# A change to a kernel

A Trainium2 kernel in Tile. Each change is traced through the code before it is run; then its result is given, and at the end why.

## The inputs

From the reference program:

~~~python
D_MODEL = 2048
BATCH = 1
SEQ = 512
DEPTH = 1
MLA_HEADS = 8
MLA_Q_RANK = 512
MLA_KV_RANK = 256
MLA_NOPE_DIM = 128
MLA_ROPE_DIM = 64
MLA_QK_DIM = MLA_NOPE_DIM + MLA_ROPE_DIM
MLA_V_DIM = 128
MLA_WIDTH = MLA_HEADS * MLA_V_DIM
ROPE_THETA = 10000.0
Q_BLOCK = 128
NEG_INF = -1e30
GLA_HEADS = 4
GLA_VALUE_DIM = D_MODEL // 2
GLA_KEY_DIM = GLA_VALUE_DIM // 2
GLA_HEAD_K = GLA_KEY_DIM // GLA_HEADS
GLA_HEAD_V = GLA_VALUE_DIM // GLA_HEADS
GLA_GATE_RANK = 16
GLA_GATE_TAU = 16.0
GLA_CHUNK = 64
MIX_WIDTH = MLA_WIDTH + GLA_VALUE_DIM
IN_SPLITS = (MLA_Q_RANK, MLA_KV_RANK, MLA_ROPE_DIM,
             GLA_KEY_DIM, GLA_KEY_DIM, GLA_VALUE_DIM, GLA_GATE_RANK, GLA_VALUE_DIM)
IN_COLS = sum(IN_SPLITS)
D_FF = -(-8 * D_MODEL // (3 * 256)) * 256
N_MOD = 6
RMS_EPS = 1e-6
kernel_name = "hybrid_mla_gla_sandwich_adaln_block"
_drawn_inputs = setup_inputs
def setup_inputs(seed: int = 0) -> dict:
    key = jax.random.key(seed)
    ks = jax.random.split(key, 24)
    f32 = jnp.float32
    L = DEPTH
    def nrm(k, shape, scale):
        return jax.random.normal(k, shape, f32) * scale
    def gain(k, shape):
        return 1.0 + 0.02 * jax.random.normal(k, shape, f32)
    offsets = jax.random.randint(ks[2], (BATCH, 1), 0, 4096, dtype=jnp.int32)
    positions = offsets + jnp.arange(SEQ, dtype=jnp.int32)[None, :]
    return {
        'x': nrm(ks[0], (BATCH, SEQ, D_MODEL), 1.0),
        'c': nrm(ks[1], (BATCH, D_MODEL), 1.0),
        'positions': positions,
        'w_ada': nrm(ks[3], (L, D_MODEL, N_MOD * D_MODEL), D_MODEL ** -0.5),
        'b_ada': nrm(ks[4], (L, N_MOD * D_MODEL), 0.01),
        'g_pre_mix': gain(ks[5], (L, D_MODEL)),
        'g_post_mix': gain(ks[6], (L, D_MODEL)),
        'w_in': nrm(ks[7], (L, D_MODEL, IN_COLS), D_MODEL ** -0.5),
        'g_q': gain(ks[8], (L, MLA_Q_RANK)),
        'w_uq': nrm(ks[9], (L, MLA_Q_RANK, MLA_HEADS * MLA_QK_DIM), MLA_Q_RANK ** -0.5),
        'g_kv': gain(ks[10], (L, MLA_KV_RANK)),
        'w_uk': nrm(ks[11], (L, MLA_KV_RANK, MLA_HEADS * MLA_NOPE_DIM), MLA_KV_RANK ** -0.5),
        'w_uv': nrm(ks[12], (L, MLA_KV_RANK, MLA_HEADS * MLA_V_DIM), MLA_KV_RANK ** -0.5),
        'w_gate_up': nrm(ks[13], (L, GLA_GATE_RANK, GLA_KEY_DIM), GLA_GATE_RANK ** -0.5),
        'b_gate': nrm(ks[14], (L, GLA_KEY_DIM), 0.1),
        'g_gla': gain(ks[15], (L, GLA_HEAD_V)),
        'w_out': nrm(ks[16], (L, MIX_WIDTH, D_MODEL), MIX_WIDTH ** -0.5),
        'g_pre_ffn': gain(ks[17], (L, D_MODEL)),
        'g_post_ffn': gain(ks[18], (L, D_MODEL)),
        'w_ffn_gate': nrm(ks[19], (L, D_MODEL, D_FF), D_MODEL ** -0.5),
        'w_ffn_up': nrm(ks[20], (L, D_MODEL, D_FF), D_MODEL ** -0.5),
        'w_ffn_down': nrm(ks[21], (L, D_FF, D_MODEL), D_FF ** -0.5),
    }
def setup_inputs(seed=0):
    import zlib
    import numpy as np
    out = dict(_drawn_inputs(seed))
    spreads = {}
    factors = {'g_pre_mix': 3.062,
     'g_post_mix': 5.035,
     'g_q': 8.0,
     'g_kv': 8.0,
     'g_gla': 16.941,
     'g_pre_ffn': 13.057,
     'g_post_ffn': 21.781}
    for name, (base, spread) in spreads.items():
        noise = np.random.default_rng([zlib.crc32(name.encode()), seed]).standard_normal(out[name].shape)
        drawn = base * np.exp(spread * noise) if base else spread * noise
        out[name] = __import__('jax').numpy.asarray(drawn.astype(out[name].dtype))
    for name, factor in factors.items():
        out[name] = (out[name] * factor).astype(out[name].dtype)
    return out
~~~

## The kernel

This version passes the check below.

~~~python
import itertools
import math
from contextlib import ExitStack, contextmanager
import numpy as np
import concourse.bass as bass
import concourse.tile as tile
from concourse import mybir
from concourse._compat import with_exitstack
F32 = mybir.dt.float32
F32R = mybir.dt.float32r
I32 = mybir.dt.int32
AF = mybir.ActivationFunctionType
ALU = mybir.AluOpType
AX = mybir.AxisListType
PSUM = bass.MemoryType.PSUM
DRAM = bass.MemoryType.DRAM
P = 128
S = 512
D = 2048
KT = D // P
DFF = 5632
NT = S // P
EPS = 1e-6
MAGIC = 12582912.0
N_T2 = 73
NBLK = DFF // 256
PRO = 6
ATT_SCALE = 192.0 ** -0.5
GLA_SCALE = 128.0 ** -0.5
ORDER = [[(k, b) for k in range(4) for b in range(4)], [(k, b) for b in range(4) for k in range(4)]]
INV2PI = []
_rest = 1.0 / (2.0 * math.pi)
for _ in range(4):
    _e = math.floor(math.log2(abs(_rest)))
    _q = 2.0 ** (_e - 11)
    _c = round(_rest / _q) * _q
    INV2PI.append(_c)
    _rest -= _c
C_BADA, C_GPRE, C_GPOST, C_GPREF, C_GPOSTF, C_GQ, C_GKV, C_GGLA = 0, 96, 112, 128, 144, 160, 164, 166
N_COLS = 168
K_ID, K_MASK, K_U, K_PQ, K_PD, K_DD, K_TRI, K_FREQ = 0, 128, 256, 384, 512, 640, 768, 896
N_CST = 897
def shape_constants():
    cst = np.zeros((P, N_CST), np.float32)
    i = np.arange(P)
    row, col = i[:, None], i[None, :]
    cst[:, K_ID:K_ID + P] = row == col
    cst[:, K_MASK:K_MASK + P] = np.where(col <= row, 0.0, -1e30)
    cst[:, K_U:K_U + P] = np.where((row <= col) & (row // 64 == col // 64), 1.0 / 16.0, 0.0)
    cst[:, K_PQ:K_PQ + P] = row == (col ^ 32)
    cst[:, K_PD:K_PD + P] = (row - 64) == ((col % 64) ^ 32)
    cst[:, K_DD:K_DD + P] = (row - 64) == (col % 64)
    cst[:, K_TRI:K_TRI + P] = row <= col
    freq = np.array([1.0, 0.7498942017555237, 0.5623413324356079, 0.4216965138912201, 0.3162277638912201, 0.23713736236095428, 0.17782793939113617, 0.1333521455526352, 0.10000000149011612, 0.07498941570520401, 0.05623412877321243, 0.04216964915394783, 0.03162277862429619, 0.0237137358635664, 0.017782794311642647, 0.01333521492779255, 0.009999999776482582, 0.007498942315578461, 0.005623413249850273, 0.0042169648222625256, 0.003162277862429619, 0.0023713738191872835, 0.0017782794311642647, 0.0013335214462131262, 0.0010000000474974513, 0.0007498941849917173, 0.000562341301701963, 0.00042169648804701865, 0.0003162277862429619, 0.0002373713848291114, 0.00017782794020604342, 0.0001333521504420787], np.float32)
    cst[:, K_FREQ] = freq[i % 32]
    sel = np.zeros((P, 2, 4, P), np.float32)
    for b in range(4):
        hit = row == 32 * b + col % 32
        sel[:, 0, b] = hit
        sel[:, 1, b] = np.where(hit, np.where(col % 64 < 32, -1.0, 1.0), 0.0)
    return cst, sel.reshape(P, 1024)
@with_exitstack
def block_kernel(ctx, tc, x, c, pos, w_ada, cols, w_g1, w_kqvr, w_uq, w_uk, w_uv, wg17,
                 w_out, w_fg, w_fu, w_fd, w_fl, cst, sel, out):
    nc = tc.nc
    ep = ctx.enter_context
    cp = ep(tc.tile_pool(name="cp", bufs=1))
    sp = ep(tc.tile_pool(name="sp", bufs=N_T2))
    wp = ep(tc.tile_pool(name="wp", bufs=4))
    sm = ep(tc.tile_pool(name="sm", bufs=8))
    pp = ep(tc.tile_pool(name="pp", bufs=4, space=PSUM))
    dp = ep(tc.tile_pool(name="dp", bufs=1, space=DRAM))
    V, A, T = nc.vector, nc.scalar, nc.tensor
    dma = nc.sync.dma_start
    dma2 = nc.gpsimd.dma_start
    uid = [0]
    last_act = [None]
    def nm(s):
        uid[0] += 1
        return f"{s}_{uid[0]}"
    @contextmanager
    def in_order():
        n0 = len(nc.cur_bb.bb.instructions)
        yield
        prev = None
        for i in nc.cur_bb.bb.instructions[n0:]:
            if i.engine == mybir.EngineType.PE:
                if prev is not None:
                    tc.add_manual_dep(i, prev.name, mybir.DependencyInfo(
                        mybir.DependencyClass.NoSync, mybir.DependencyReason.DATA), reason="in order")
                prev = i
    def t2(dt=F32, n=512):
        return sp.tile([P, n], dt, tag="t2k", name=nm("t"))
    def bank(g):
        return pp.tile([P, 512], F32, tag="ps" + g, name=nm("ps"), bufs=4)
    def small(n, tag, bufs=8):
        return sm.tile([P, n], F32, tag=tag, name=nm(tag), bufs=bufs)
    crow = wp.tile([P, D], F32, tag="wr", name="crow")
    nc.scalar.dma_start(out=crow[0:1, :], in_=c)
    cs = cp.tile([P, N_CST], F32, name="cs")
    dma2(out=cs[:, :P], in_=cst[:, :P])
    pc = cp.tile([P, N_COLS], F32, name="pc")
    dma2(out=pc, in_=cols)
    xt_ = [[t2() for _ in range(4)] for _ in range(NT)]
    for t in range(NT):
        for n in range(4):
            dma(out=xt_[t][n], in_=x[t, :, n * 512:(n + 1) * 512])
    cB = wp.tile([P, D], F32, tag="wr", name="cB")
    ones = cp.tile([P, P], F32, name="ones")
    V.memset(ones, 1.0)
    bias = cp.tile([P, 4], F32, name="bias")
    V.memset(bias[:, 0:1], math.pi / 2)
    V.memset(bias[:, 1:2], 1.0)
    halfpi_b, one_b = bias[:, 0:1], bias[:, 1:2]
    ident = cs[:, K_ID:K_ID + P]
    dmask = cs[:, K_MASK:K_MASK + P]
    U = cs[:, K_U:K_U + P]
    for n in range(4):
        cn = crow[0:1, n * 512:(n + 1) * 512]
        A.activation(cn, cn, AF.Silu)
    A.activation(bias[0:1, 2:3], crow[0:1, D - 1:D], AF.Sqrt, scale=0.0)
    for n in range(4):
        ps = bank("A")
        T.matmul(ps, lhsT=ones[0:1, :], rhs=crow[0:1, n * 512:(n + 1) * 512], start=True, stop=True)
        V.tensor_copy(out=cB[:, n * 512:(n + 1) * 512], in_=ps)
    def rsqrt(src, n, w=1):
        v, y, b = small(w, "rv"), small(w, "ry"), small(w, "rb")
        V.tensor_scalar(v, src, 1.0 / n, EPS, op0=ALU.mult, op1=ALU.add)
        last_act[0] = A.activation(y, v, AF.Sqrt)
        V.reciprocal(y, y)
        V.scalar_tensor_tensor(out=b, in0=v, scalar=-0.5, in1=y, op0=ALU.mult, op1=ALU.mult)
        V.tensor_tensor(out=b, in0=b, in1=y, op=ALU.mult)
        V.scalar_tensor_tensor(out=y, in0=b, scalar=1.5, in1=y, op0=ALU.add, op1=ALU.mult)
        return y
    def token_sums(sqs, n, add=True):
        while add and len(sqs) > 1:
            V.tensor_tensor(out=sqs[0], in0=sqs[0], in1=sqs[1], op=ALU.add)
            sqs = sqs[2:] + sqs[:1]
        ps = bank("B")
        for t in range(NT):
            for i, sq in enumerate(sqs):
                T.matmul(ps[:, t:t + 1], lhsT=sq[:, t * P:(t + 1) * P], rhs=ones[:, 0:1],
                         start=(i == 0), stop=(i == len(sqs) - 1))
        r = rsqrt(ps[:, 0:NT], n, NT)
        return diagonals([r[:, t:t + 1] for t in range(NT)])
    def diagonals(columns):
        dg = t2()
        for k, col in enumerate(columns):
            V.tensor_scalar(dg[:, k * P:(k + 1) * P], ident, col, None, op0=ALU.mult)
        return dg
    def spread(dg):
        ps, row = bank("B"), t2()
        T.matmul(ps, lhsT=ones, rhs=dg, start=True, stop=True)
        A.copy(out=row, in_=ps)
        return row
    def token_rows(sqs, n):
        return spread(token_sums(sqs, n))
    def load_split(src, nkt, ncol):
        raw = wp.tile([P, 2048], F32, tag="wr", name=nm("wr"))
        dma(out=raw[:, :nkt * ncol], in_=src)
        per = 1024 // ncol if ncol <= 1024 else 1
        parts = []
        for k0 in range(0, nkt, per):
            n = min(per, nkt - k0) * ncol
            r = raw[:, k0 * ncol:k0 * ncol + n]
            hi = wp.tile([P, 1024], F32R, tag="wh", name=nm("hi"), bufs=8)
            lo = wp.tile([P, 1024], F32R, tag="wh", name=nm("lo"), bufs=8)
            A.copy(out=hi[:, :n], in_=r)
            V.tensor_tensor(out=lo[:, :n], in0=r, in1=hi[:, :n], op=ALU.subtract)
            for k in range(min(per, nkt - k0)):
                parts.append((hi[:, k * ncol:(k + 1) * ncol], lo[:, k * ncol:(k + 1) * ncol]))
        return parts
    def split(src, hi, lo):
        V.tensor_copy(out=hi, in_=src)
        V.tensor_tensor(out=lo, in0=src, in1=hi, op=ALU.subtract)
    def mm3(ps, lh, rh, start, stop):
        (a, b), (c_, d_) = lh, rh
        T.matmul(ps, lhsT=a, rhs=c_, start=start, stop=False)
        T.matmul(ps, lhsT=a, rhs=d_, start=False, stop=False)
        T.matmul(ps, lhsT=b, rhs=c_, start=False, stop=stop)
    def cut(pair, a, n):
        return pair[0][:, a:a + n], pair[1][:, a:a + n]
    adac = cp.tile([P, 96], F32, name="adac")
    def ada(j):
        raw = wp.tile([P, 2048], F32, tag="wr", name=nm("wr"))
        dma(out=raw, in_=w_ada[j])
        V.tensor_tensor_reduce(out=raw, in0=raw, in1=cB, scale=1.0, scalar=0.0,
                               op0=ALU.mult, op1=ALU.add, accum_out=adac[:, j:j + 1])
    b1 = cp.tile([P, 32], F32, name="b1")
    V.tensor_scalar(b1[:, 0:16], pc[:, 16:32], 1.0, None, op0=ALU.add)
    V.tensor_scalar(b1[:, 16:32], pc[:, 64:80], 1.0, None, op0=ALU.add)
    scol = cp.tile([P, 32], F32, name="scol")
    shcol = cp.tile([P, 32], F32, name="shcol")
    ggcol = cp.tile([P, 32], F32, name="ggcol")
    def mod_cols(i, j0, n):
        o, s = 48 * i, slice(16 * i + j0, 16 * i + j0 + n)
        g = pc[:, (C_GPRE, C_GPREF)[i] + j0:(C_GPRE, C_GPREF)[i] + j0 + n]
        V.tensor_tensor(out=scol[:, s], in0=adac[:, o + 16 + j0:o + 16 + j0 + n], in1=b1[:, s], op=ALU.add)
        V.tensor_tensor(out=scol[:, s], in0=scol[:, s], in1=g, op=ALU.mult)
        V.tensor_tensor(out=shcol[:, s], in0=adac[:, o + j0:o + j0 + n], in1=pc[:, o + j0:o + j0 + n], op=ALU.add)
    def gate_rows(i, rows):
        o = 48 * i + 32
        s = slice(16 * i, 16 * i + 16)
        gp = (C_GPOST, C_GPOSTF)[i]
        V.tensor_tensor(out=ggcol[:, s], in0=adac[:, o:o + 16], in1=pc[:, o:o + 16], op=ALU.add)
        V.tensor_tensor(out=ggcol[:, s], in0=ggcol[:, s], in1=pc[:, gp:gp + 16], op=ALU.mult)
        ps, rowd = bank("B"), dp.tile([16, P], F32, name=f"gg{i}")
        T.transpose(ps[:16, :P], ggcol[:, s], ident)
        r16 = t2(F32, P)
        V.tensor_copy(out=r16[:16, :], in_=ps[:16, :P])
        dma2(out=rowd, in_=r16[:16, :])
        flat = rowd.rearrange("a b -> (a b)").unsqueeze(0)
        for n in range(4):
            dma2(out=rows[n], in_=flat[:, n * 512:(n + 1) * 512].partition_broadcast(P))
        return rows
    xs, sq = small(16, "xs16", 1), [t2(), t2()]
    for t in range(NT):
        for n in range(4):
            acc, xx = xs[:, 4 * t + n:4 * t + n + 1], xt_[t][n]
            if t == NT - 1:
                V.tensor_tensor_reduce(out=sq[1], in0=xx, in1=xx, scale=1.0, scalar=0.0,
                                       op0=ALU.mult, op1=ALU.add, accum_out=acc)
            else:
                A.activation(sq[0], xx, AF.Square, accum_out=acc)
    v = small(NT, "v4", 1)
    V.tensor_reduce(out=v, in_=xs.rearrange("p (t n) -> p t n", n=4), axis=AX.X, op=ALU.add)
    v = rsqrt(v, D, NT)
    dgx = []
    for t in range(NT):
        dg = t2(F32, P)
        behind = V.tensor_scalar(dg, ident, v[:, t:t + 1], None, op0=ALU.mult)
        dgx.append(dg)
    xn = []
    def normalise(n):
        for _ in range(n):
            k, ps, t_ = len(xn), bank("B"), t2()
            for t in range(NT):
                T.matmul(ps[:, t * P:(t + 1) * P], lhsT=xt_[t][k // 4][:, (k % 4) * P:(k % 4 + 1) * P], rhs=dgx[t],
                         start=True, stop=True)
            A.copy(out=t_, in_=ps)
            xn.append(t_)
    hT = []
    def modulate(k):
        ada(16 + k)
        ada(k)
        mod_cols(0, k, 1)
        h, hi, lo = t2(), t2(F32R), t2(F32R)
        A.activation(hi, xn[k], AF.Identity, scale=scol[:, k:k + 1], bias=shcol[:, k:k + 1])
        A.activation(h, xn[k], AF.Identity, scale=scol[:, k:k + 1], bias=shcol[:, k:k + 1])
        V.tensor_tensor(out=lo, in0=h, in1=hi, op=ALU.subtract)
        hT.append((hi, lo))
    def evict(pss):
        res = []
        for i, ps in enumerate(pss):
            t = t2()
            (A.copy if i % 2 else V.tensor_copy)(out=t, in_=ps)
            res.append(t)
        return res
    def spill(tiles, name):
        res = []
        for t in tiles:
            d = dp.tile([P, 512], F32, name=nm(name))
            dma2(out=d, in_=t)
            res.append(d)
        return res
    def fetch(d):
        t = t2()
        dma2(out=t, in_=d)
        return t
    def g1_sweep(k0, k1, ahead, w=None):
        pss = [bank("A") for _ in range(4)] + [bank("B") for _ in range(3)]
        for k in range(k0, k1):
            if k % 2 == 0 and k > 0:
                w = load_split(w_g1[k // 2], 2, 896)
            if len(hT) < min(KT, k + 1 + ahead):
                modulate(len(hT))
            if k0 == 0:
                normalise(k + 2)
            for b in range(7):
                mm3(pss[b], cut(w[k % 2], b * P, P), hT[k], k == k0, k == k1 - 1)
        return pss
    def two_sweep(c0, q0, q1, token_major, ahead):
        pss = [bank("A") for _ in range(4)] + [bank("B") for _ in range(4)]
        for kq in range(q0, q1):
            for half in range(2):
                w = load_split(w_kqvr[c0 + half, kq], 4, 512)
                for k in range(ahead[2 * (kq - q0) + half]):
                    modulate(len(hT))
                for k in range(4):
                    for b in range(4):
                        first, last = kq == q0 and k == 0, kq == q1 - 1 and k == 3
                        if token_major:
                            mm3(pss[4 * half + b], cut(hT[4 * kq + k], b * P, P), w[k], first, last)
                        else:
                            mm3(pss[4 * half + b], cut(w[k], b * P, P), hT[4 * kq + k], first, last)
        return pss
    def add_up(pss, parts):
        for ps, t in zip(pss, parts):
            V.tensor_tensor(out=t, in0=ps, in1=t, op=ALU.add)
    with tc.issue_after(behind.ins), tc.issue_after(last_act[0].ins):
        normalise(1)
        modulate(0)
        w = load_split(w_g1[0], 2, 896)
        normalise(1)
        g1 = evict(g1_sweep(0, 4, 0, w))
    qk = evict(two_sweep(0, 0, 2, False, (2, 1, 1, 0)))
    vp = evict(two_sweep(2, 0, 2, True, (1, 1, 1, 2)))
    dma(out=cs[:, P:], in_=cst[:, P:])
    selt = [t2(), t2()]
    for which in range(2):
        dma2(out=selt[which], in_=sel[:, which * 512:(which + 1) * 512])
    pi = t2(I32, P)
    for b in range(4):
        dma2(out=pi[32 * b:32 * b + 32, :], in_=pos[b:b + 1].partition_broadcast(32))
    rt = [t2(F32, P) for _ in range(5)]
    ang, al, tt, fr, acc = rt
    ah = t2(F32R, P)
    V.tensor_copy(out=ang, in_=pi)
    V.tensor_scalar(ang, ang, cs[:, K_FREQ:K_FREQ + 1], None, op0=ALU.mult)
    V.tensor_copy(out=ah, in_=ang)
    V.tensor_tensor(out=al, in0=ang, in1=ah, op=ALU.subtract)
    V.tensor_tensor(out=ang, in0=ang, in1=al, op=ALU.subtract)
    def frac(dst, t):
        V.tensor_scalar(fr, t, MAGIC, None, op0=ALU.add)
        V.scalar_tensor_tensor(out=dst, in0=fr, scalar=-MAGIC, in1=t, op0=ALU.add, op1=ALU.subtract)
    first = True
    for part in (ang, al):
        for ci, cc in enumerate(INV2PI):
            V.tensor_scalar(tt, part, cc, None, op0=ALU.mult)
            frac(tt, tt)
            if ci == 0:
                frac(tt, tt)
                V.tensor_scalar(tt, tt, -1.0, None, op0=ALU.mult)
            if first:
                V.tensor_copy(out=acc, in_=tt)
            else:
                V.tensor_tensor(out=acc, in0=acc, in1=tt, op=ALU.add)
            first = False
    frac(acc, acc)
    V.scalar_tensor_tensor(out=tt, in0=acc, scalar=-1.0, in1=acc, op0=ALU.mult, op1=ALU.max)
    A.activation(al, acc, AF.Sin, scale=6.283185)
    A.activation(ang, tt, AF.Sin, scale=-6.283185, bias=halfpi_b)
    add_up(g1_sweep(4, KT, 8), g1)
    tabs = []
    for which, src in ((0, ang), (1, al)):
        ps = bank("B")
        for b in range(4):
            T.matmul(ps[:, b * P:(b + 1) * P], lhsT=selt[which][:, b * P:(b + 1) * P],
                     rhs=src, start=True, stop=True)
        t = t2()
        A.copy(out=t, in_=ps)
        tabs.append(t)
    cosT, sinT = tabs
    cq, akr = g1[:6], g1[6]
    def split_new(t):
        hi, lo = t2(F32R), t2(F32R)
        split(t, hi, lo)
        return hi, lo
    def lowrank(tiles, n, g0):
        sqs = [t2() for _ in tiles]
        for t, sq in zip(tiles, sqs):
            A.activation(sq, t, AF.Square)
        r = token_rows(sqs, n)
        for i, t in enumerate(tiles):
            V.scalar_tensor_tensor(out=t, in0=t, scalar=pc[:, g0 + i:g0 + i + 1], in1=r, op0=ALU.mult, op1=ALU.mult)
    def ada_rest():
        for o in (32, 64, 48, 80):
            for i in range(16):
                ada(o + i)
                if o + i == 63:
                    mod_cols(1, 0, 16)
                yield
        while True:
            yield
    more = ada_rest()
    vd, rd = [], []
    def fill_qk():
        for half in range(2):
            pss = [bank("A") for _ in range(4)]
            for kq in (2, 3):
                w = load_split(w_kqvr[half, kq], 4, 512)
                for _ in range(4):
                    next(more)
                for k, b in ORDER[kq == 3]:
                    mm3(pss[b], cut(w[k], b * P, P), hT[4 * kq + k], kq + k == 2, kq + k == 6)
                if kq == 3:
                    add_up(pss, qk[4 * half:4 * half + 4])
                    qk[4 * half:4 * half + 4] = spill(qk[4 * half:4 * half + 4], "qk")
                yield
    def fill_vr():
        for ci in range(4):
            pss = [bank("A") for _ in range(4)]
            k0 = 2 if ci < 2 else 0
            for kq in range(k0, 4):
                w = load_split(w_kqvr[2 + ci, kq], 4, 512)
                for _ in range(3):
                    next(more)
                for k, b in ORDER[kq == 3]:
                    first, last = kq == k0 and k == 0, kq + k == 6
                    if ci < 2:
                        mm3(pss[b], cut(hT[4 * kq + k], b * P, P), w[k], first, last)
                    else:
                        mm3(pss[b], cut(w[k], b * P, P), hT[4 * kq + k], first, last)
                if kq == 3:
                    if ci < 2:
                        add_up(pss, vp[4 * ci:4 * ci + 4])
                        vd.append(spill(vp[4 * ci:4 * ci + 4], "v"))
                    else:
                        for ps in pss:
                            t = t2()
                            A.activation(t, ps, AF.Silu)
                            rd.extend(spill([t], "r"))
                yield
    mixd = [None] * 16
    og = [[None] * 4 for _ in range(NT)]
    mixm = [None] * 8
    def fill_out():
        todo = [(n, q) for n in range(4) for q in range(2)]
        ahead = load_split(w_out[0, 0], 4, 512)
        for i, (n, q) in enumerate(todo):
            w = ahead
            if i < 7:
                ahead = load_split(w_out[todo[i + 1]], 4, 512)
            for _ in range(1 + q):
                next(more)
            if q == 0:
                pss = [bank("A") for _ in range(NT)]
            for t in range(NT):
                for k in range(4):
                    mm3(pss[t], cut(mixm[4 * q + k], t * P, P), w[k], q + k == 0, q + k == 4)
                if q == 1:
                    o = t2()
                    (A.copy if t % 2 else V.tensor_copy)(out=o, in_=pss[t])
                    og[t][n] = spill([o], "og")[0]
                yield
    fills = itertools.chain(fill_qk(), fill_vr())
    fill = lambda: next(fills, None)
    lowrank(cq[4:], 256, C_GKV)
    fill()
    lowrank(cq[:4], 512, C_GQ)
    fill()
    ckv = [split_new(t) for t in cq[4:]]
    def rope(dst, raw_ps, swp_ps):
        V.tensor_tensor(out=dst, in0=raw_ps, in1=cosT, op=ALU.mult)
        s = t2()
        V.tensor_tensor(out=s, in0=swp_ps, in1=sinT, op=ALU.mult)
        V.tensor_tensor(out=dst, in0=dst, in1=s, op=ALU.add)
    krope = t2()
    ps1, ps2 = bank("B"), bank("B")
    T.matmul(ps1, lhsT=cs[:, K_DD:K_DD + P], rhs=akr, start=True, stop=True)
    T.matmul(ps2, lhsT=cs[:, K_PD:K_PD + P], rhs=akr, start=True, stop=True)
    rope(krope, ps1, ps2)
    a17 = t2()
    V.memset(a17[0:32, :], 1.0)
    V.tensor_copy(out=a17[0:16, :], in_=akr[0:16, :])
    cqn = [split_new(t) for t in cq[:4]]
    def v_half(half):
        w = load_split(w_uv[half], 2, 512)
        pss = [bank("B") for _ in range(4)]
        for k in range(2):
            for b in range(4):
                mm3(pss[b], cut(ckv[k], b * P, P), w[k], k == 0, k == 1)
        return evict(pss)
    def mla_proj(p):
        w = load_split(w_uq[p], 4, 384)
        pss = [bank("B") for _ in range(3)]
        for k in range(4):
            for b in range(3):
                mm3(pss[b], cut(w[k], b * P, P), cqn[k], k == 0, k == 3)
        qraw = t2()
        A.copy(out=qraw, in_=pss[2])
        qn = evict(pss[:2])
        sw = bank("B")
        T.matmul(sw, lhsT=cs[:, K_PQ:K_PQ + P], rhs=qraw, start=True, stop=True)
        qr = t2()
        rope(qr, qraw, sw)
        w = load_split(w_uk[p], 2, 256)
        pss = [bank("B") for _ in range(2)]
        for k in range(2):
            for b in range(2):
                mm3(pss[b], cut(w[k], b * P, P), ckv[k], k == 0, k == 1)
        return qn, qr, evict(pss)
    def scores(pj, h, i):
        qn, qr, kn = pj
        hh = h % 2
        rows = slice(64 * hh, 64 * hh + 64)
        W = (i + 1) * P
        qs = slice(i * P, (i + 1) * P)
        sc = bank("B")
        T.matmul(sc[:, :W], lhsT=qn[hh][:, qs], rhs=kn[hh][:, :W], start=True, stop=False)
        T.matmul(sc[:, :W], lhsT=qr[rows, qs], rhs=krope[rows, :W], start=False, stop=True)
        V.tensor_tensor(out=sc[:, qs], in0=sc[:, qs], in1=dmask, op=ALU.add)
        mx = small(1, "mx")
        V.tensor_reduce(out=mx, in_=sc[:, :W], axis=AX.X, op=ALU.max)
        V.tensor_scalar(mx, mx, -ATT_SCALE, None, op0=ALU.mult)
        pr = t2()
        sumc = small(1, "sum")
        A.activation(pr[:, :W], sc[:, :W], AF.Exp, scale=ATT_SCALE, bias=mx, accum_out=sumc)
        rc = small(1, "rc")
        V.reciprocal(rc, sumc)
        V.tensor_scalar(pr[:, :W], pr[:, :W], rc, None, op0=ALU.mult)
        return pr
    heads = {}
    def values(pr, vh, h, i):
        W = (i + 1) * P
        qs = slice(i * P, (i + 1) * P)
        pt = bank("B")
        for j in range(i + 1):
            T.transpose(pt[:, j * P:(j + 1) * P], pr[:, j * P:(j + 1) * P], ident)
        pT = t2()
        A.copy(out=pT[:, :W], in_=pt[:, :W])
        if i == 0:
            heads[h] = bank("B")
        po = heads[h]
        for j in range(i + 1):
            T.matmul(po[:, qs], lhsT=vh[j][:, (h % 4) * P:(h % 4 + 1) * P], rhs=pT[:, j * P:(j + 1) * P],
                     start=(j == 0), stop=(j == i))
        if i == NT - 1:
            o = t2()
            A.copy(out=o, in_=po)
            if h < 6:
                mixd[h] = spill([o], "mix")[0]
            else:
                mixm[h] = split_new(o)
    la, attz, gm = [], [], []
    def gla_gates():
        wg = t2()
        dma2(out=wg[:17, :], in_=wg17)
        gpre, gexp = [], []
        for t in range(NT):
            ps = bank("B")
            T.matmul(ps, lhsT=a17[0:17, t * P:(t + 1) * P], rhs=wg[:17, :], start=True, stop=True)
            g = t2()
            A.copy(out=g, in_=ps)
            gpre.append(g)
            e = t2()
            V.scalar_tensor_tensor(out=e, in0=g, scalar=-1.0, in1=g, op0=ALU.mult, op1=ALU.min)
            gexp.append(e)
        for e in gexp:
            A.activation(e, e, AF.Exp)
        for e in gexp:
            A.activation(e, e, AF.Ln, bias=one_b)
        for g, e in zip(gpre, gexp):
            V.scalar_tensor_tensor(out=g, in0=g, scalar=0.0, in1=e, op0=ALU.min, op1=ALU.subtract)
            la.append(g)
        gm.append(t2(I32))
        for t in range(NT):
            V.tensor_copy(out=gm[0][:, t * P:(t + 1) * P], in_=cs[:, K_TRI:K_TRI + P])
        for i in range(2):
            z = t2()
            V.memset(z, 0.0)
            attz.append(z)
    pend = []
    LOOK = 2
    def attend(pj, vh, h, i):
        pend.append((scores(pj, h, i), vh, h, i))
        if len(pend) > LOOK:
            values(*pend.pop(0))
    vg = []
    def gla_head(g):
        q_, k_ = fetch(qk[g]), fetch(qk[4 + g])
        if g % 2 == 0:
            vg[:] = [fetch(d) for d in vd[g // 2]]
        vt = list(vg)
        vo = (g % 2) * 256
        yield
        bc = bank("B")
        for t in range(NT):
            T.matmul(bc[:, t * P:(t + 1) * P], lhsT=la[t][:, g * P:(g + 1) * P], rhs=U, start=True, stop=True)
        e1, e2, e3 = t2(), t2(), t2()
        last = small(8, "last")
        bcv = bc.rearrange("p (n c) -> p n c", c=64)
        V.tensor_copy(out=last, in_=bcv[:, :, 63])
        A.activation(e1, bc, AF.Exp)
        A.activation(e2, bc, AF.Exp, scale=-1.0)
        V.tensor_tensor(out=e3.rearrange("p (n c) -> p n c", c=64), in0=bcv,
                        in1=last.unsqueeze(2).to_broadcast([P, 8, 64]), op=ALU.subtract)
        A.activation(e3, e3, AF.Exp, scale=-1.0)
        dec = small(8, "dec")
        A.activation(dec, last, AF.Exp)
        V.scalar_tensor_tensor(out=e1, in0=q_, scalar=GLA_SCALE, in1=e1, op0=ALU.mult, op1=ALU.mult)
        V.tensor_tensor(out=e2, in0=k_, in1=e2, op=ALU.mult)
        V.tensor_tensor(out=e3, in0=k_, in1=e3, op=ALU.mult)
        ev, od = dec[:, 0:8:2], dec[:, 1:8:2]
        f1, f2, dd = facs[g % 2] + [small(4, "dd")]
        V.tensor_copy(out=f1[:, 1:8:2], in_=ev)
        V.tensor_copy(out=f2[:, 0:8:2], in_=od)
        V.tensor_tensor(out=dd, in0=ev, in1=od, op=ALU.mult)
        e1x, e3x = t2(), t2()
        for dst, src, f in ((e3x, e3, f2), (e1x, e1, f1)):
            V.tensor_tensor(out=dst.rearrange("p (n c) -> p n c", c=64), in0=src.rearrange("p (n c) -> p n c", c=64),
                            in1=f.unsqueeze(2).to_broadcast([P, 8, 64]), op=ALU.mult)
        yield
        at = bank("B")
        for t in range(NT):
            s, s0, s1 = slice(t * P, (t + 1) * P), slice(t * P, t * P + 64), slice(t * P + 64, (t + 1) * P)
            T.matmul(at[:, s], lhsT=e2[:, s], rhs=e1[:, s], start=True, stop=True)
            T.matmul(at[0:64, s1], lhsT=e3[:, s0], rhs=e1[:, s1], start=True, stop=True)
        az = attz[g % 2]
        V.copy_predicated(out=az, mask=gm[0], data=at)
        kd = bank("B")
        for t in range(3):
            s = slice(t * P, (t + 1) * P)
            T.transpose(kd[:, s], e3x[:, s], ident)
        kdT = t2()
        A.copy(out=kdT[:, :3 * P], in_=kd[:, :3 * P])
        yield
        st, ds = [t2(), t2()], [bank("B"), bank("B")]
        half = lambda x, t: x[t // 2][:, (t % 2) * 256:(t % 2) * 256 + 256]
        for t in range(3):
            T.matmul(half(ds, t), lhsT=kdT[:, t * P:(t + 1) * P], rhs=vt[t][:, vo:vo + 256], start=True, stop=True)
        for t in range(3):
            if t == 0:
                V.tensor_copy(out=half(st, 0), in_=half(ds, 0))
            else:
                V.scalar_tensor_tensor(out=half(st, t), in0=half(st, t - 1), scalar=dd[:, t:t + 1], in1=half(ds, t),
                                       op0=ALU.mult, op1=ALU.add)
        yield
        rg = [fetch(rd[2 * g + b]) for b in range(2)]
        po = [bank("B"), bank("B")]
        sqs = [t2(), t2()]
        for b in range(2):
            vs = slice(vo + b * P, vo + (b + 1) * P)
            for t in range(NT):
                T.matmul(po[b][:, t * P:(t + 1) * P], lhsT=vt[t][:, vs], rhs=az[:, t * P:(t + 1) * P],
                         start=(t == 0), stop=False)
            for t in range(3):
                T.matmul(po[b][:, (t + 1) * P:(t + 2) * P], lhsT=half(st, t)[:, b * P:(b + 1) * P],
                         rhs=e1x[:, (t + 1) * P:(t + 2) * P], start=False, stop=(t == 2))
            A.activation(sqs[b], po[b], AF.Square)
            yield
        dg = token_sums(sqs, 256, False)
        yield
        r = spread(dg)
        for b in range(2):
            o = t2()
            V.scalar_tensor_tensor(out=o, in0=po[b], scalar=pc[:, C_GGLA + b:C_GGLA + b + 1], in1=r,
                                   op0=ALU.mult, op1=ALU.mult)
            V.tensor_tensor(out=o, in0=o, in1=rg[b], op=ALU.mult)
            mixg[2 * g + b] = o
    mixg = [None] * 8
    facs = [[cp.tile([P, 8], F32, name=nm("fac")) for _ in range(2)] for _ in range(2)]
    for f in facs[0] + facs[1]:
        V.memset(f, 1.0)
    gens = [gla_head(g) for g in range(4)]
    for p in range(4):
        if p % 2 == 0:
            vh = v_half(p // 2)
            if p == 0:
                fill()
        pj = mla_proj(p)
        if p == 0:
            fill()
        for u in range(8):
            attend(pj, vh, 2 * p + u // 4, u % 4)
            if u % 3 == 1:
                fill()
            if p == 3 and u in (0, 3):
                for h in range(u, u + 3):
                    mixm[h] = split_new(fetch(mixd[h]))
            if p == 3 and u == 2:
                gla_gates()
            if p == 3 and u == 5:
                next(gens[0])
                next(gens[0])
    while pend:
        values(*pend.pop(0))
    for _ in fills:
        pass
    chunks = fill_out()
    ggm = gate_rows(0, [t2() for _ in range(4)])
    with in_order():
        for slot in range(18):
            for g in range(4):
                step = slot - 4 * g
                if 0 <= step < 6:
                    next(gens[g], None)
                    next(chunks)
                    if step in (0, 3):
                        next(chunks)
                if step == -3:
                    next(gens[g])
                    next(gens[g])
        for _ in chunks:
            pass
    x1d = [dp.tile([P, D], F32, name=f"x1d{t}") for t in range(NT)]
    mixg = [split_new(o) for o in mixg]
    osum = cp.tile([P, 16], F32, name="osum")
    def second_norm(t):
        v = small(1, "v1")
        V.tensor_reduce(out=v, in_=osum[:, 4 * t:4 * t + 4], axis=AX.X, op=ALU.add)
        v = rsqrt(v, D)
        xs = small(4, "xs")
        xt = wp.tile([P, 2048], F32, tag="wr", name=nm("wr"))
        dma(out=xt, in_=x[t])
        for n in range(4):
            xs_ = xt[:, n * 512:(n + 1) * 512]
            V.scalar_tensor_tensor(out=og[t][n], in0=og[t][n], scalar=v, in1=xs_, op0=ALU.mult, op1=ALU.add)
            dma2(out=x1d[t][:, n * 512:(n + 1) * 512], in_=og[t][n])
            A.activation(xs_, og[t][n], AF.Square, accum_out=xs[:, n:n + 1])
        v2 = small(1, "v2")
        V.tensor_reduce(out=v2, in_=xs, axis=AX.X, op=ALU.add)
        v2 = rsqrt(v2, D)
        yield
        for n in range(4):
            y = t2()
            A.activation(y, og[t][n], AF.Copy, scale=v2)
            ps = bank("B")
            for k in range(4):
                T.transpose(ps[:, k * P:(k + 1) * P], y[:, k * P:(k + 1) * P], ident)
            for k in range(4):
                kk = 4 * n + k
                if kk % 2 == 0 and t % 2 == 0:
                    h2[t // 2][kk // 2] = t2()
                o = (kk % 2) * 256 + (t % 2) * P
                A.activation(h2[t // 2][kk // 2][:, o:o + P], ps[:, k * P:(k + 1) * P], AF.Identity,
                             scale=scol[:, 16 + kk:17 + kk], bias=shcol[:, 16 + kk:17 + kk])
            yield
    def parts(src):
        hi, lo = t2(F32R), t2(F32R)
        A.copy(out=hi, in_=src)
        V.tensor_tensor(out=lo, in0=src, in1=hi, op=ALU.subtract)
        return hi, lo
    def minus(out, a, b):
        V.tensor_tensor(out=out, in0=a, in1=b, op=ALU.subtract)
    h2 = [[None] * 8, [None] * 8]
    form = {n: [None] * 4 for n in ("a11", "a12", "a22", "s1", "s2", "s3", "s4")}
    def first_forms():
        for j in range(4):
            form["a11"][j] = parts(h2[0][j])
            yield
        for j in range(4):
            form["a12"][j] = parts(h2[0][4 + j])
            yield
    def more_forms():
        s2 = [None] * 4
        for j in range(4):
            a11, a21, a22 = h2[0][j], h2[1][j], h2[1][4 + j]
            s1 = t2()
            minus(s1, a21, a22)
            form["s1"][j] = parts(s1)
            minus(a21, a21, a11)
            form["s3"][j] = parts(a21)
            minus(a11, a11, s1)
            s2[j] = a11
            form["s2"][j] = parts(a11)
            yield
        for j in range(4):
            form["a22"][j] = parts(h2[1][4 + j])
            a12 = h2[0][4 + j]
            minus(a12, a12, s2[j])
            form["s4"][j] = parts(a12)
            yield
    norms = iter(())
    def advance(n):
        for _ in range(n):
            next(norms, None)
    def out_group(n, toks, steps=0):
        pss = {t: bank("A") for t in toks}
        for q in range(2):
            w = load_split(w_out[n, 2 + q], 4, 512)
            for k in range(4):
                for t in toks:
                    mm3(pss[t], cut(mixg[4 * q + k], t * P, P), w[k], q + k == 0, q + k == 4)
            advance(steps)
        for t in toks:
            o = og[t][n] = fetch(og[t][n])
            V.tensor_tensor(out=o, in0=pss[t], in1=o, op=ALU.add)
            A.activation(pss[t], o, AF.Square, accum_out=osum[:, 4 * t + n:4 * t + n + 1])
            V.tensor_tensor(out=o, in0=o, in1=ggm[n], op=ALU.mult)
    for n in range(1):
        out_group(n, range(NT))
    for th in range(2):
        toks = (2 * th, 2 * th + 1)
        for n in range(1, 4):
            out_group(n, toks, 3)
        advance(30)
        norms = itertools.chain(*[second_norm(t) for t in toks], (first_forms, more_forms)[th]())
    def wtile():
        return wp.tile([P, 1024], F32R, tag="wh", name=nm("wh"), bufs=8)
    def wparts(src):
        hi, lo = wtile(), wtile()
        A.copy(out=hi, in_=src)
        V.tensor_tensor(out=lo, in0=src, in1=hi, op=ALU.subtract)
        return hi, lo
    def raw_of(src):
        raw = wp.tile([P, 2048], F32, tag="wr", name=nm("wr"))
        dma(out=raw, in_=src)
        return raw
    def up_product(ps, w, f, s, first, last):
        for kk in range(4):
            rh = cut(form[f][2 * s + kk // 2], (kk % 2) * 256, 256)
            for b in range(2):
                mm3(ps[:, b * 256:(b + 1) * 256], cut(w, kk * 256 + b * P, P), rh,
                    first and kk + b == 0, last and kk + b == 4)
    def vadd(out, a, b):
        V.tensor_tensor(out=out, in0=a, in1=b, op=ALU.add)
    early = []
    for j in range(PRO):
        raws = [raw_of(w_fg[j, s]) for s in range(2)]
        q1, sg = t2(), t2()
        for f, o in (("a11", 0), ("a12", 1024)):
            ps = bank("A")
            for s in range(2):
                up_product(ps, wparts(raws[s][:, o:o + 1024]), f, s, s == 0, s == 1)
                advance(2)
            if f == "a11":
                A.copy(out=q1, in_=ps)
        vadd(sg, ps, q1)
        A.activation(sg, sg, AF.Silu)
        early.append((q1, sg))
    advance(30)
    gd = []
    def spill_parts(src):
        made = []
        for v in parts(src):
            d = dp.tile([P, 512], F32, name=nm("gd"))
            dma2(out=d, in_=v.bitcast(F32))
            made.append(d)
        return made
    def pair_forms(g1, g2):
        (a11, a21), (a12, a22) = g1, g2
        made = {}
        made["a11"], made["a12"], made["a22"] = [spill_parts(v) for v in (a11, a12, a22)]
        minus(a22, a21, a22)
        made["s1"] = spill_parts(a22)
        minus(a21, a21, a11)
        made["s3"] = spill_parts(a21)
        minus(a11, a11, a22)
        made["s2"] = spill_parts(a11)
        minus(a12, a12, a11)
        made["s4"] = spill_parts(a12)
        return made
    g = []
    for j in range(NBLK):
        pss = {}
        for s in range(2):
            gr, ur = raw_of(w_fg[j, s]), raw_of(w_fu[j, s])
            b11, b21, b12, b22 = gr[:, :1024], gr[:, 1024:], ur[:, :1024], ur[:, 1024:]
            def product(name, f, src, tag):
                if s == 0:
                    pss[name] = bank(tag)
                up_product(pss[name], wparts(src), f, s, s == 0, s == 1)
            if j >= PRO:
                product("q1", "a11", b11, "A")
                if s == 1:
                    q1 = t2()
                    A.copy(out=q1, in_=pss["q1"])
                product("q2", "a12", b21, "A")
                if s == 1:
                    sg = t2()
                    vadd(sg, pss["q2"], q1)
                    A.activation(sg, sg, AF.Silu)
            else:
                q1, sg = early[j]
            vadd(b11, b11, b12)
            vadd(b12, b12, b22)
            product("q5", "s1", b11, "A")
            product("r7", "s3", b12, "A")
            vadd(b11, b11, b22)
            product("r6", "s2", b11, "B")
            if s == 1:
                w_, c22 = t2(), t2()
                minus(q1, pss["r6"], q1)
                vadd(w_, pss["r7"], q1)
                vadd(q1, pss["q5"], q1)
                vadd(c22, pss["q5"], w_)
            vadd(b11, b11, b21)
            product("q4", "a22", b11, "B")
            if s == 1:
                minus(w_, pss["q4"], w_)
                A.activation(w_, w_, AF.Silu)
                V.tensor_tensor(out=c22, in0=c22, in1=w_, op=ALU.mult)
            product("r3", "s4", b22, "B")
            if s == 1:
                vadd(q1, pss["r3"], q1)
                V.tensor_tensor(out=q1, in0=q1, in1=sg, op=ALU.mult)
        g.append((q1, c22))
        if len(g) == 2:
            if j < NBLK - 1:
                gd.append(pair_forms(*g))
            else:
                gd.append([[spill_parts(v) for v in blk] for blk in g])
            g = []
    def back(d):
        t = t2(F32R)
        dma2(out=t.bitcast(F32), in_=d)
        return t
    acc = [[{} for _ in range(2)] for _ in range(2)]
    for c_ in range(NBLK // 4):
        fs = {}
        for p in range(2):
            def product(name, f, src):
                if f not in fs:
                    fs[f] = [[back(d) for d in gd[2 * c_ + q][f]] for q in range(2)]
                w = [wparts(src[:, o:o + 1024]) for o in (0, 1024)]
                for tk in range(2):
                    ps = bank("AB"[tk])
                    for kk in range(4):
                        mm3(ps, cut(fs[f][kk // 2], (kk % 2) * 256 + tk * P, P), cut(w[kk // 2], (kk % 2) * 512, 512),
                            kk == 0, kk == 3)
                    if c_ == 0:
                        a = acc[p][tk][name] = t2()
                        A.copy(out=a, in_=ps)
                    else:
                        a = acc[p][tk][name]
                        vadd(a, ps, a)
            b11, b21 = raw_of(w_fd[c_, 0, 2 * p]), raw_of(w_fd[c_, 1, 2 * p])
            product("q1", "a11", b11)
            b22, b12 = raw_of(w_fd[c_, 1, 2 * p + 1]), raw_of(w_fd[c_, 0, 2 * p + 1])
            product("q2", "a12", b21)
            vadd(b11, b11, b12)
            vadd(b12, b12, b22)
            product("r3", "s4", b22)
            product("q5", "s1", b11)
            product("r7", "s3", b12)
            vadd(b11, b11, b22)
            product("r6", "s2", b11)
            vadd(b11, b11, b21)
            product("q4", "a22", b11)
            if c_ == NBLK // 4 - 1:
                for tk in range(2):
                    a = acc[p][tk]
                    vadd(a["q2"], a["q2"], a["q1"])
                    minus(a["r6"], a["r6"], a["q1"])
                    vadd(a["r7"], a["r7"], a["r6"])
                    vadd(a["r6"], a["r6"], a["q5"])
                    vadd(a["r6"], a["r6"], a["r3"])
                    vadd(a["q5"], a["q5"], a["r7"])
                    minus(a["q4"], a["q4"], a["r7"])
    facc = [[acc[n // 2][t % 2][("q2", "r6", "q4", "q5")[2 * (t // 2) + n % 2]] for n in range(4)] for t in range(NT)]
    ggf = gate_rows(1, [t2() for _ in range(4)])
    gl = [[[back(d) for d in v] for v in blk] for blk in gd[-1]]
    wl = []
    for n in range(4):
        raw = raw_of(w_fl[n])
        row = []
        for k in range(4):
            hi, lo = t2(F32R), t2(F32R)
            r = raw[:, k * 512:(k + 1) * 512]
            A.copy(out=hi, in_=r)
            minus(lo, r, hi)
            row.append((hi, lo))
        wl.append(row)
    fsum = cp.tile([P, 4 * NT + 1], F32, name="fsum")
    for t in range(NT):
        xt = wp.tile([P, 2048], F32, tag="wr", name=nm("wr"))
        dma(out=xt, in_=x1d[t])
        parts_ = [(n, 0, 512) for n in range(4)]
        if t == NT - 1:
            parts_[3:] = [(3, 0, 256), (3, 256, 256)]
        for j, (n, o, w) in enumerate(parts_):
            ps = bank("AB"[t % 2])[:, 0:w]
            for k in range(4):
                mm3(ps, cut(gl[k // 2][t // 2], (k % 2) * 256 + (t % 2) * P, P), cut(wl[n][k], o, w), k == 0, k == 3)
            f = facc[t][n][:, o:o + w]
            V.tensor_tensor(out=f, in0=ps, in1=f, op=ALU.add)
            sq = t2()[:, 0:w]
            A.activation(sq, f, AF.Square, accum_out=fsum[:, 4 * t + j:4 * t + j + 1])
            V.tensor_tensor(out=f, in0=f, in1=ggf[n][:, o:o + w], op=ALU.mult)
        v = small(1, "v1")
        V.tensor_reduce(out=v, in_=fsum[:, 4 * t:4 * t + len(parts_)], axis=AX.X, op=ALU.add)
        v = rsqrt(v, D)
        for n in range(4):
            f = facc[t][n]
            V.scalar_tensor_tensor(out=f, in0=f, scalar=v, in1=xt[:, n * 512:(n + 1) * 512],
                                   op0=ALU.mult, op1=ALU.add)
            dma(out=out[t, :, n * 512:(n + 1) * 512], in_=f)
def pieces(w, kq, nc):
    k, n = w.shape
    return w.reshape(k // (P * kq), kq, P, n // nc, nc).transpose(3, 0, 2, 1, 4).reshape(
        n // nc, k // (P * kq), P, kq * nc)
def lay_out(i):
    a = {}
    x = np.asarray(i["x"])[0]
    a["x"] = x.reshape(NT, P, D)
    a["c"] = np.asarray(i["c"])
    a["pos"] = np.asarray(i["positions"]).reshape(4, P)
    a["w_ada"] = np.asarray(i["w_ada"])[0].T.reshape(96, P, D)
    colsrc = [i[n] for n in ("b_ada", "g_pre_mix", "g_post_mix", "g_pre_ffn", "g_post_ffn", "g_q", "g_kv", "g_gla")]
    a["cols"] = np.concatenate([np.asarray(v)[0].reshape(-1, P).T for v in colsrc], axis=1)
    w = np.asarray(i["w_in"])[0]
    g1 = np.concatenate([w[:, :768], w[:, 2880:2896], np.zeros((D, 48), w.dtype), w[:, 768:832]], axis=1)
    a["w_g1"] = pieces(g1, 2, 896)[0]
    kqvr = np.concatenate([w[:, 832:2880], w[:, 2896:3920]], axis=1)
    a["w_kqvr"] = pieces(kqvr, 4, 512)
    uq = np.asarray(i["w_uq"])[0].reshape(512, 4, 2, 192)
    uq = np.concatenate([uq[..., :128].reshape(512, 4, 256), uq[..., 128:].reshape(512, 4, 128)], axis=2)
    a["w_uq"] = pieces(uq.reshape(512, 1536), 4, 384)[:, 0]
    a["w_uk"] = pieces(np.asarray(i["w_uk"])[0], 2, 256)[:, 0]
    a["w_uv"] = pieces(np.asarray(i["w_uv"])[0], 2, 512)[:, 0]
    a["wg17"] = np.concatenate([np.asarray(i["w_gate_up"])[0], np.asarray(i["b_gate"])], axis=0)
    a["w_out"] = pieces(np.asarray(i["w_out"])[0], 4, 512)
    for n, src in (("w_fg", "w_ffn_gate"), ("w_fu", "w_ffn_up")):
        w = np.asarray(i[src])[0].reshape(2, 2, 4, P, NBLK, 256)
        a[n] = w.transpose(4, 1, 3, 0, 2, 5).reshape(NBLK, 2, P, 2048)
    fd = np.asarray(i["w_ffn_down"])[0]
    n = 1024 * (NBLK // 4)
    a["w_fd"] = fd[:n].reshape(NBLK // 4, 2, 2, 2, P, 4, 512).transpose(0, 2, 5, 4, 1, 3, 6).reshape(
        NBLK // 4, 2, 4, P, 2048)
    a["w_fl"] = pieces(fd[n:], 4, 512)[:, 0]
    a["cst"], a["sel"] = shape_constants()
    return {k: np.ascontiguousarray(v) for k, v in a.items()}
def kernel(**inputs):
    import concourse.bacc as bacc
    from concourse.bass_utils import run_bass_kernel_spmd
    nc = bacc.Bacc("TRN2", target_bir_lowering=False, num_devices=1, dynamic_dma_scratch_size=4096)
    arrays = lay_out(inputs)
    args = [nc.dram_tensor(n, v.shape, mybir.dt.from_np(v.dtype), kind="ExternalInput").ap()
            for n, v in arrays.items()]
    args.append(nc.dram_tensor("y", (NT, P, D), F32, kind="ExternalOutput").ap())
    with tile.TileContext(nc) as tc:
        block_kernel(tc, *args)
    r = run_bass_kernel_spmd(nc, [arrays], core_ids=[0])
    return r.results[0]["y"].reshape(1, S, D)
~~~

## The check

Each version is built for the chip and then run in the instruction-level simulator with its race detector on. The run must end, and the outputs must be finite and agree with the reference within bounds. A version can fail by a data race, a semaphore race, a deadlock, NaN or inf, wrong values, a read of memory that it has not written, or a refusal by the build. The simulator fills memory that was never written with NaN and refuses most reads of bytes that still belong to an earlier tile. Tile gives a tile its slot at its first write; tiles of one tag take their slots in the order in which the code first writes them, while other ready work may be reordered; a deadlock over slots is found when the kernel is built.

## Change 1, to the kernel above

~~~diff
--- before.py
+++ after.py
@@ -643,6 +643,7 @@
     for f in facs[0] + facs[1]:
         V.memset(f, 1.0)
     gens = [gla_head(g) for g in range(4)]
+    chunks = fill_out()
     for p in range(4):
         if p % 2 == 0:
             vh = v_half(p // 2)
@@ -663,11 +664,13 @@
             if p == 3 and u == 5:
                 next(gens[0])
                 next(gens[0])
+            if p == 3 and u > 5:
+                next(chunks)
     while pend:
         values(*pend.pop(0))
+        next(chunks)
     for _ in fills:
         pass
-    chunks = fill_out()
     ggm = gate_rows(0, [t2() for _ in range(4)])
     with in_order():
         for slot in range(18):
@@ -676,7 +679,7 @@
                 if 0 <= step < 6:
                     next(gens[g], None)
                     next(chunks)
-                    if step in (0, 3):
+                    if step == 0:
                         next(chunks)
                 if step == -3:
                     next(gens[g])
~~~

### Trace

1. The diff, hunk by hunk.
 - Hunk 1 makes the `fill_out()` generator before the `p` loop. Nothing executes until the first `next`.
 - Hunk 2 adds `next(chunks)` at p=3 for u=6 and u=7 and after each `values` of the drain, and drops the later creation. It touches tag `psA` (4 banks), tags `wr` (4) and `wh` (8), `mixm`, and `more`.
 - Hunk 3 reduces the extra `next(chunks)` from steps 0 and 3 to step 0 only.

2. Count of chunks. The `yield` of `fill_out` stands inside `for t in range(NT)`, so 8 entries of `todo` give 32 yields. Before, 24 steps plus 2 extras for each of 4 heads made 32. After, 2 in the loop, 2 in the drain (`pend` holds 2 entries with `LOOK = 2`), then 24 + 4, again make 32. `next(chunks)` never runs out.

3. Is `mixm` filled in time? The four early chunks are i=0, (n,q)=(0,0), t=0..3, reading `mixm[0..3]`. `mixm[0..2]` are set at u=0 and `mixm[3..5]` at u=3, both before u=6. Head 5's last `values`, index 23, pops at index 25 (p=3, u=1), so `mixd[5]` exists by u=3. `mixm[7]` comes from index 31, the last `values` of the drain, and its first use is chunk 5, inside `in_order()`. No None is subscripted.

4. Where do the fills stand at u=6? `fill_qk` yields 2×2 = 4 times. `fill_vr` yields 2, 2, 4, 4 = 12 times. Calls: 2 at the `lowrank` lines, 2 extra at p=0, and u=1, 4, 7 for each p, 12 more: 16 in all. Fills 13 to 16 are ci=3, kq=0..3. Fill 13 runs at p=2, u=7; fills 14, 15, 16 run at p=3, u=1, 4, 7. So at u=6 ci=3 is open, with kq=3 still missing.

5. Banks. For ci=3, `pss = [bank("A") for _ in range(4)]` is first written in fill 13, and all four banks accumulate until kq=3. Their last readers are the `A.activation(t, ps, AF.Silu)` lines in fill 16. Tag `psA` has `bufs=4`, so ci=3 owns every slot. At u=6, `fill_out` takes four new `bank("A")` tiles, and the t=0 `mm3` first writes `pss[0]`. That write must wait for a ci=3 bank, hence for fill 16's matmuls and Silu.

6. Can fill 16 overtake the blocked chunk? Other ready work may be reordered, so its operands decide. It calls `load_split(w_kqvr[5, 3], 4, 512)`: `per` = 1024/512 = 2, two groups, a `hi` and a `lo` each, 4 tiles of `wh` out of 8.

7. Who holds `wh`? The first `next(chunks)` at u=6 runs `ahead = load_split(w_out[0, 0], 4, 512)`, 4 tiles, and then, since i=0 < 7, `load_split(todo[1])`, 4 more. These 8 are first written before fill 16's four, in code order, so they fill the tag once fill 15's have gone. Fill 16's first `hi` needs the slot of a `w_out[0, 0]` tile.

8. When are those released? Each is read by `mm3(pss[t], ..., w[k], ...)` for every t=0..3. t=0 is traced at u=6, t=1 at u=7 after the fill, t=2 and t=3 in the drain. All of these write `psA` tiles that have no slot yet (step 5). The `w_out[0, 1]` tiles are read only at i=1, later still, accumulating into the same banks.

9. The cycle: chunk t=0 waits for an A bank; the A bank waits for fill 16's Silu; fill 16's matmuls wait for their `wh` tiles; those wait for `w_out[0, 0]`'s release; that waits for chunk t=0..3. Reordering cannot break it, because every link is a slot or data dependence and none is queue order. In the earlier code `for _ in fills: pass` stood before the first chunk, so ci=3 had closed.

10. Remaining places. `wr` has 4 slots, and each raw tile is released after its copy and subtract, so it adds no hold. The advance of `more` inside chunks only moves `ada` columns: `mod_cols(1, 0, 16)` still follows its source columns, and `gate_rows(0)` needs columns 32..47, the first 16 draws. The fills alone draw far more than 16 before it. The hunk 3 spacing is harmless by count. Bank exclusivity between tiles is kept by slots, and Tile adds the waits for the accesses that it sees, so no race appears.

11. Weighing: one fault, certain on every schedule, met while slots are assigned during the build. The forecast is a deadlock over the `psA` and `wh` slots.

Verdict before the run: it deadlocks (chance of passing: 3 in 100).

### Result

The version deadlocked.

~~~text
DeadlockException: Deadlock detected!
Tile ps_905_4034 (needed by I-4038, InstMatmult from kernel.py::178) is waiting for a slot of tag 'psA' of pool 'pp' (bufs=4); all of that tag's slots are held by ps_740_3435, ps_741_3436, ps_742_3437, ps_743_3438.
Tile hi_917_4072 (needed by I-4074, InstTensorCopy from kernel.py::168) is waiting for a slot of tag 'wh' of pool 'wp' (bufs=8); all of that tag's slots are held by hi_895_4013, hi_897_4017, hi_900_4023, hi_902_4027, lo_896_4014, lo_898_4018, lo_901_4024, lo_903_4028.
Tile wr_989_4402 (needed by I-4403, InstDMACopy from kernel.py::186) is waiting for a slot of tag 'wr' of pool 'wp' (bufs=4); all of that tag's slots are held by cB_110, wr_916_4070, wr_948_4247, wr_984_4392.
Tile ps_945_4231 (needed by I-4232, InstMatmult from kernel.py::597) is waiting for a slot of tag 'psB' of pool 'pp' (bufs=4); all of that tag's slots are held by ps_893_4009, ps_932_4165, ps_934_4186, ps_943_4221.
If the tiles on a line above must be live at the same time, raise bufs= for their tag or give some of them another tag.
  line 1015, in kernel: with tile.TileContext(nc) as tc:
~~~

## Trying a fix

Steps 5 to 9 found this: ps_905 waits for psA, held by ps_740 to ps_743 (ci=3), while hi_917 (fill 16) waits for wh, held by hi_895 to lo_903 (two w_out loads). The psB and wr lines likely follow. Fill 16 must precede the first chunk.

~~~diff
--- before.py
+++ after.py
@@ -666,4 +666,5 @@
                 next(gens[0])
             if p == 3 and u > 5:
+                fill()
                 next(chunks)
     while pend:
~~~

At u=6 the added fill() is call 16 and the last fill, so the ci=3 banks close and its wh tiles are read before chunk 1; later calls return None. All four early chunks stay, and the count stays 32. The draws of more stay 52 from the fills plus 12 from the chunks. Fill 16 moves ahead by one u, which frees hT sooner. The remaining risk is the t2k total of 73, whose peak should not rise. Chance of passing: 88 in 100.

The patched version passed the check.

The run confirms that this order builds and passes; the patched version was not run on a chip. The patch cures the fault: all four early chunks stay, and only fill 16's place in code order moves, by one u. "Fill 16 must precede the first chunk" is too strong: leaving four `wh` slots free for fill 16 would also break this ring. The run shows no t2k deadlock, but it does not measure that tag's peak.

## Why change 1 failed

The rule comes from the stated slot rule, and the message bears it out: a tag's slots go out in the order of first writes in the code and return only after the last use. An open accumulation group must therefore not depend on slots that other work takes first and cannot give back until that group has closed. Before the change, fill 16 at p=3, u=7 had already closed the ci=3 group when the first chunk came, so `for _ in fills: pass` had no fill left to draw.

On a chip. The build stops while the instructions are being ordered, so no program exists and nothing reaches a chip.

The trace in hindsight. Steps 4 to 9 decided it, and they hold against the message.

Step 10 is false where it says "`wr` has 4 slots, and each raw tile is released after its copy and subtract, so it adds no hold". `cB` keeps one slot while `ada` draws remain, leaving 3 to rotate, and a raw tile stays held while its copy waits for `wh`: the message lists cB_110 and wr_916_4070 among the `wr` holders. The `psB` stall is in no step.

The other counts hold on recount: 32 yields, 16 fills, index 23 popped at index 25, 4 tiles per `load_split`. The pass of the patched version shows that the early `mixm` reads and the single extra at step 0 meet the check, with all 32 chunks drawn by explicit calls.

To carry over. When a generator's work is moved earlier among others that share its tags, find which accumulation group is still open at the first call, and count whether the new loads, while their readers wait for that group, leave it as many weight slots as it still needs to finish.
